# A change to a kernel

A Trainium2 kernel in raw Bass. Each change is traced through the code before it is run; then its result is given, and at the end why.

## The inputs

From the reference program:

~~~python
D_MODEL = 1024
BATCH = 1
SEQ = 256
DEPTH = 2
N_MIXERS = 2
N_HEADS = 8
HEAD_DIM = D_MODEL // N_HEADS
ATTN_WIDTH = N_HEADS * HEAD_DIM
BLOCK = 256
TOPK_BLOCKS = 3
QUERY_CHUNK = 32
CONV_WIDTH = 3
D_FF = int(math.ceil((8 * D_MODEL / 3) / 256) * 256)
N_ATTN_LAYERS = (DEPTH + 1) // 2
N_CONV_LAYERS = DEPTH // 2
EPS = 1e-6
N_A_LAYERS = DEPTH // 2
N_B_LAYERS = DEPTH - N_A_LAYERS
MIX_W = D_MODEL
MEM_LEN = 256
MEM_HEADS = 4
MEM_HEAD_DIM = 64
MEM_W = MEM_HEADS * MEM_HEAD_DIM
SEQ_MIX_W = MIX_W - MEM_W
HGRN_EXPAND = 128
HGRN_HEADS = SEQ_MIX_W // HGRN_EXPAND
HGRN_DK = HGRN_EXPAND
HGRN_DV = SEQ_MIX_W // HGRN_HEADS
HGRN_CHUNK = 64
SB_HEAD_DIM = 64
SB_HEADS = SEQ_MIX_W // SB_HEAD_DIM
SB_BLOCK = 128
A_IN_W = 4 * SEQ_MIX_W + MEM_W
B_IN_W = SEQ_MIX_W + MEM_W
N_GROUPS = 4
EXPERTS_PER_GROUP = 4
N_EXPERTS = N_GROUPS * EXPERTS_PER_GROUP
TOP_K_IN_GROUP = 2
D_EXPERT = 256
DEEPNORM_ALPHA = (2 * DEPTH) ** 0.25
DEEPNORM_BETA = (8 * DEPTH) ** -0.25
def setup_inputs(seed=0):
    out = dict(first_inputs(seed))
    for name, value in second_inputs(seed + 1).items():
        if name != "x":
            out[name + "_2"] = value
    return out
def setup_inputs(seed=0):
    import zlib
    import numpy as np
    out = dict(_drawn_inputs(seed))
    spreads = {}
    factors = {'norm_mix': 3.464,
     'norm_ffn': 4.515,
     'q_gain': 8.0,
     'k_gain': 8.0,
     'mem_2': 3.461,
     'a_gnorm_2': 8.0,
     'w_mem_kv_2': 2.999,
     'b_group_2': 8.0,
     'b_router_2': 8.0}
    for name, (base, spread) in spreads.items():
        noise = np.random.default_rng([zlib.crc32(name.encode()), seed]).standard_normal(out[name].shape)
        drawn = base * np.exp(spread * noise) if base else spread * noise
        out[name] = __import__('jax').numpy.asarray(drawn.astype(out[name].dtype))
    for name, factor in factors.items():
        out[name] = (out[name] * factor).astype(out[name].dtype)
    return out
~~~

## The kernel

This version passes the check below. Parts that the changes do not touch are left out, as marked.

~~~python
from contextlib import ExitStack, contextmanager
import concourse.bass as bass
from concourse import mybir
F32 = mybir.dt.float32
F32R = mybir.dt.float32r
U8 = mybir.dt.uint8
I32 = mybir.dt.int32
ALU = mybir.AluOpType
ACT = mybir.ActivationFunctionType
AX = mybir.AxisListType
P = 128
S = 256
TT = S // P
D = 1024
KT = D // P
NC = 512
UK = 4
RAW = 6
SPL = 3
# ... lines 20 to 22 left out
FW = 256
NFF = FF // FW
NEXP = 16
GRP = 4
NTILE = NEXP + GRP
MIX = 768
HG = MIX // P
SBH = MIX // 64
# ... lines 31 to 33 left out
class Count:
    def __init__(self, sem):
        self.sem, self.n, self.per, self.it = sem, 0, 0, None
    def value(self, ahead=0):
        return self.n + ahead if self.it is None else self.it * self.per + (self.n + ahead)
    def up(self, by=1):
        self.n += by
        return self.value()
@contextmanager
def looped(eng, times, counts):
# ... lines 44 to 46 left out
            c.per, c.it = per, it
        yield it
    for c, per in counts.items():
        assert c.n == base[c] + per, (c.sem, c.n, base[c], per)
# ... lines 51 to 57 stand in the diff
    return out
# ... lines 59 to 65 stand in the diff
    plan["end"] = at
    return plan
PLAN = stream_plan()
GBANK = (0, 1, 4, 5, 6, 7, 4, 5)
C_C, C_NMIX, C_NFFN, C_CONV, C_QG, C_KG, C_GN, C_BADA, C_LN = 0, 8, 24, 40, 64, 65, 66, 72, 168
NCOL = 232
def build(nc, A, out):
    ctx = ExitStack()
    with ctx:
# ... lines 75 to 79 left out
        wh = [sb(f"w_high{i}", [P, UK, NC], F32R) for i in range(SPL)]
        wl = [sb(f"w_low{i}", [P, UK, NC], F32R) for i in range(SPL)]
        xs = sb("x_rows", [P, TT, D])
        hh = sb("h_high", [P, KT, S], F32R)
        hl = sb("h_low", [P, KT, S], F32R)
        FT = sb("features", [P, 20, S])
# ... lines 86 to 88 left out
        tv = sb("rows", [P, TT, D])
        W = sb("scratch", [P, 41 * 256])
# ... lines 91 to 93 left out
        ident = sb("ident", [P, P])
# ... lines 95 to 135 left out
        ps = ctx.enter_context(nc.psum_tensor("ps", [P, 8, 512], F32))
# ... lines 137 to 149 left out
        l_split = sem("l_split")
        unit_used = sem("unit_used")
# ... lines 152 to 165 left out
        hh_ready = sem("hh_ready")
        h_ready = sem("h_ready")
        lin_evac = sem("lin_evac")
# ... lines 169 to 173 left out
        s_ready = sem("s_ready")
        nmax_ready = sem("nmax_ready")
        e_ready = sem("e_ready")
        p_ready = sem("p_ready")
        pt_ready = sem("pt_ready")
        pt_evac = sem("pt_evac")
        o_ready = sem("o_ready")
        oh_ready = sem("oh_ready")
        ol_ready = sem("ol_ready")
        l_ready = sem("l_ready")
        sp_ready = sem("sp_ready")
        rest_ready = sem("rest_ready")
        la_ready = sem("la_ready")
# ... lines 187 to 241 left out
        def ln_cols(kind, layer):
            o = C_LN + 32 * kind + 8 * layer
            return cols[:, o:o + 8], cols[:, o + 16:o + 24]
        def moba_wave(w):
            heads = []
            for h in (2 * w, 2 * w + 1):
                q, k, v = FT[:, h, :], FT[:, 8 + h, :], tv[:, :, h * P:(h + 1) * P]
                heads.append(dict(
# ... lines 250 to 256 stand in the diff
                r = slice(64 * a, 64 * a + 64)
                q, k = FT[r, 18 + w, :], mk[r, l, w, :]
                v = mv[:, l, :, 128 * w + 64 * a:128 * w + 64 * a + 64]
# ... lines 260 to 277 stand in the diff
        def out_of(w, m, banks):
            return ps[:, banks["outs"] + w % 2, 0:S * m["nb"]].rearrange("p (b t) -> p b t", t=S)
# ... lines 280 to 287 stand in the diff
        def turn_r(w):
            return (ah, al)[w % 2][:, :, P:S]
        def halves(x, m):
            return x.rearrange("p h (b c m) -> p (h b) c m", c=2, m=m)
# ... lines 292 to 309 left out
        def _(sp):
            xr = A["x"].rearrange("b (t p) d -> p (b t) d", p=P)
            wa = A["w_ada"][0].rearrange("(k p) n -> p k n", p=P)
# ... lines 313 to 316 left out
            sp.dma_start(cols[:, :], A["cols"]).then_inc(cols_loaded, 16)
# ... lines 318 to 327 left out
            hsp, lsp = Count(h_split), Count(l_split)
            n = [0]
            def load(src_a, src_b, dst_a, dst_b, j=0):
                u = n[0] + j
                slot = u % RAW
                if u >= RAW or hsp.it is not None:
                    sp.wait_ge(h_split, hsp.up())
                    sp.wait_ge(l_split, lsp.up())
                sp.dma_start(dst_a(raw[slot]), src_a).then_inc(raw_loaded[slot], 16)
                sp.dma_start(dst_b(raw[slot]), src_b).then_inc(raw_loaded[slot], 16)
            def columns(w, c0, width):
                v = w.rearrange("(k p) n -> p k n", p=P)
# ... lines 340 to 345 stand in the diff
                for q, k in enumerate((0, UK)):
                    load(g[:, k:k + UK, c0], u[:, k:k + UK, c0],
                         lambda r: r[:, :, 0:FW], lambda r: r[:, :, FW:2 * FW], j + q)
            def down(wd, c0, j):
                d = wd[c0, :].rearrange("(k p) (h n) -> p k h n", p=P, h=2)
                load(d[:, 0, :, :], d[:, 1, :, :], lambda r: r[:, 0:2, :], lambda r: r[:, 2:4, :], j)
# ... lines 352 to 413 left out
            for c in (2, 3, 4, 5, 0, 1):
                columns(A["w_in"][0], c * NC, NC)
            for c in range(2):
                columns(A["w_out"][0], c * NC, NC)
            dense_ffn(1)
            for l in range(DEPTH):
                columns(A["w_mem_kv_2"][l], 0, NC)
            for c0, w in ((0, 512), (512, 512), (1024, 512), (1536, 512), (2048, 256), (2304, 512), (2816, 512)):
                columns(A["a_w_in_2"][0], c0, w)
# ... lines 423 to 432 stand in the diff
            xrd = Count(x_ready)
            xrd.up(7)
            for t in range(TT):
# ... lines 436 to 439 left out
        def _(pool):
            used = Count(ada_used)
            def ada(layer, c0, c1):
                v = A["w_ada"][layer].rearrange("(k p) n -> p k n", p=P)
                def chunk(c):
                    for q in range(2):
                        pool.wait_ge(ada_used, used.up())
                        pool.dma_start(cring[:, q, :, :], v[:, q * UK:(q + 1) * UK, bass.ds(c * NC, NC)]) \
                            .then_inc(ada_loaded[q], 16)
                if layer == c0 == 0:
# ... lines 450 to 452 left out
                    c0 = 5
# ... lines 454 to 466 left out
            pool.dma_start(tv[:, :, :], A["mem_2"].rearrange("b (t p) d -> p (b t) d", p=P)).then_inc(mem_loaded, 16)
            pool.wait_ge(x_ready, xrd.up(2))
            olr = Count(ol_ready)
# ... lines 470 to 509 left out
        def _(act):
            step = Count(act_step)
            hsp, used = Count(h_split), Count(unit_used)
# ... lines 513 to 526 left out
            def ahead(upto):
                while n[0] < upto + SPL:
                    split()
                    n[0] += 1
            xt, v, hhr = Count(xt_ready), Count(v_ready), Count(hh_ready)
            rtr, xrd, x0r = Count(root_ready), Count(x_ready), Count(x0_ready)
            evac = Count(lin_evac)
# ... lines 534 to 593 left out
            lin = [0]
            def pair(b=0, e=2):
                return ps[:, 2 * (lin[0] % 2) + b:2 * (lin[0] % 2) + e, :]
            def chunk_ready(ph, c):
                ahead(PLAN[ph] + 2 * c + 1)
                act.wait_ge(unit_used, PLAN[ph] + 2 * c + 2)
# ... lines 600 to 609 left out
            nmx, er = Count(nmax_ready), Count(e_ready)
            ptr, pte = Count(pt_ready), Count(pt_evac)
            orr, ohr = Count(o_ready), Count(oh_ready)
            def head_out(src, dst):
                act.wait_ge(o_ready, orr.up())
                act.activation(dst, src, ACT.Copy).then_inc(oh_ready, 1)
                act.wait_ge(oh_ready, ohr.up())
            def exps(waves, banks, w):
                act.wait_ge(nmax_ready, nmx.up())
                for a in range(2):
                    for t, (c0, c1) in enumerate(waves[w]["spans"]):
                        c = 4 * (w % 2) + 2 * a + t
                        i = act.activation(prob(w)[:, a, c0:c1], score_banks(w, banks)[:, a, c0:c1], ACT.Exp,
                                           bias=st[:, 8 + c:9 + c], accum_out=st[:, 16 + c:17 + c])
                        if a == t == 1:
                            i.then_inc(e_ready, 1)
                            act.wait_ge(e_ready, er.up())
                        else:
                            i.then_inc(act_step, 1)
                            act.wait_ge(act_step, step.up())
            def heads(waves, banks, begun=0, between=None, after_exps=None):
                def turn_out(w):
                    act.wait_ge(pt_ready, ptr.up())
                    c = waves[w]["w"]
                    o = banks["turned"]
                    act.activation(turned(w, waves[w])[:, :, 0:c], ps[:, o:o + 2, 0:c], ACT.Copy).then_inc(pt_evac, 1)
                    act.wait_ge(pt_evac, pte.up())
# ... lines 637 to 648 left out
            for c in range(6):
# ... lines 650 to 653 left out
                if c < 4:
                    act.activation(FT[:, 4 * c:4 * c + 4, :].rearrange("p k t -> p (k t)"),
                                                  pair().rearrange("p a b -> p (a b)"), ACT.Copy).then_inc(act_step, 1)
# ... lines 657 to 659 left out
                    act.activation(sq, pair().rearrange("p a b -> p (a b)"), ACT.Square).then_inc(lin_evac, 1)
                    act.wait_ge(lin_evac, evac.up())
                else:
                    if c == 4:
                        qk_rs()
                    act.activation(tv[:, :, (c - 4) * NC:(c - 3) * NC], pair(), ACT.Copy).then_inc(lin_evac, 1)
                    act.wait_ge(lin_evac, evac.up())
                    if c == 4:
# ... lines 668 to 673 stand in the diff
            def norm_first(which, taken):
                rms_stats()
                transposed_mod(*mod(which), taken)
            wo("wo0")
# ... lines 678 to 680 left out
            def mem_part(g):
                act.wait_ge(mem_turned, mtn.up())
                act.activation(mem_h[:, 2 * g:2 * g + 2, :], ps[:, 3, :].rearrange("p (k t) -> p k t", k=2), ACT.Copy).then_inc(mem_high, 1)
            def ffn(ph, chunks, with_mem=False):
                def silu():
                    act.wait_ge(unit_used, used.up())
                    act.activation(Z[:, 0:512].rearrange("p (t n) -> p t n", t=2), ps[:, 0:2, 0:FW], ACT.Silu).then_inc(sil_ready, 1)
                    silr.up()
                def high():
                    act.wait_ge(at_ready, atr.up())
                    act.activation(ah[:, :, :], ps[:, 2, :].rearrange("p (k t) -> p k t", k=2), ACT.Copy).then_inc(ah_ready, 1)
                    ahr.up()
                def chunk(j):
                    high()
                    split(j)
                    silu()
                    split(j + 1, True)
                    split(j + 2)
# ... lines 699 to 755 left out
            def features(b0, nb, func, last=True, skip=0, scale=1.0):
                src = pair().rearrange("p a (b t) -> p (a b) t", t=S)[:, skip:skip + nb, :]
                act.activation(FT[:, b0:b0 + nb, :], src, func, scale=scale).then_inc(lin_evac if last else act_step, 1)
                act.wait_ge(lin_evac if last else act_step, (evac if last else step).up())
            def rows(c0, w):
                act.activation(tv[:, :, c0:c0 + w], pair()[:, :, 0:w], ACT.Copy).then_inc(lin_evac, 1)
                act.wait_ge(lin_evac, evac.up())
# ... lines 763 to 812 left out
            def root_logs(a):
                act.wait_ge(sq_sum, sqs.up())
                act.activation(two_heads(kd, a), ps[:, a, :].rearrange("p (b t) -> p b t", t=S), ACT.Ln, bias=eps_col[EPS],
                               scale=1.0 / P).then_inc(act_step, 1)
# ... lines 817 to 846 left out
            def moe(ph, scale, shift):
# ... lines 848 to 883 left out
                def over_in():
                    act.wait_ge(over_gathered, ovg.up())
                    act.activation(in_windows[:, GRP, :, :].rearrange("p k s -> p (k s)"),
                                   ps[:, 4:6, :].rearrange("p a c -> p (a c)"), ACT.Copy).then_inc(over_taken, 1)
                    act.wait_ge(over_taken, ovt.up())
                def turn_in(w):
                    act.activation(turn_r(w), sel_turned[:, w, :, :], ACT.Copy).then_inc(turn_high, 1)
                    thi.up()
                def y_part(h):
                    act.activation(window_h(hh, GRP)[:, 4 * h:4 * h + 4, :], ps[:, 2 + h, :].rearrange("p (k s) -> p k s", s=P),
                                   ACT.Copy).then_inc(y_high, 1)
                    yhi.up()
                def y_out(w):
                    act.wait_ge(unit_used, PLAN[ph] + 3 * (GRP * w + GRP - 1) + 5)
                    act.activation(window_h(hh, w), ps[:, 2:4, :].rearrange("p a (k s) -> p (a k) s", s=P), ACT.Copy).then_inc(y_high, 1)
# ... lines 899 to 925 left out
                act.wait_ge(y_half, 1 if ph == "moe0" else 2)
                y_part(0)
                act.wait_ge(unit_used, PLAN[ph] + 3 * NTILE)
                y_part(1)
                sct.up()
            moe("moe0", *ln_cols(0, 0))
            ahead(PLAN["kv"])
            ln_stats()
# ... lines 934 to 960 stand in the diff
                act.wait_ge(s_ready, zr.up())
                act.activation(sb_buf(w), sb_scores(w), ACT.Abs).then_inc(act_step, 1)
                act.wait_ge(act_step, step.up())
            def sb_exp(w):
                act.activation(sb_buf(w), sb_buf(w), ACT.Exp, scale=-1.0).then_inc(act_step, 1)
                act.wait_ge(act_step, step.up())
# ... lines 967 to 994 stand in the diff
            ln_rest()
            act.wait_ge(x_ready, xrd.up())
            transposed_mod(*ln_cols(0, 1), 0)
# ... lines 998 to 1001 left out
        def _(dve):
            step = Count(dve_step)
            hsp, lsp = Count(h_split), Count(l_split)
# ... lines 1005 to 1007 left out
            def split(j=0):
# ... lines 1009 to 1013 left out
                dve.tensor_tensor(wl[u % SPL][:, :, 0:w], raw[u % RAW][:, :, 0:w],
                                             wh[u % SPL][:, :, 0:w].bitcast(F32), ALU.subtract).then_inc(l_split, 1)
                lsp.up()
            def ahead(upto):
                while n[0] < upto + SPL:
                    split()
                    n[0] += 1
            rtr, xrd, x0r = Count(root_ready), Count(x_ready), Count(x0_ready)
            xn, xt, v, hhr, hr = Count(xn_ready), Count(xt_ready), Count(v_ready), Count(hh_ready), Count(h_ready)
# ... lines 1023 to 1136 left out
            sr, nmx = Count(s_ready), Count(nmax_ready)
            er, pr, ohr, olr = Count(e_ready), Count(p_ready), Count(oh_ready), Count(ol_ready)
            def head_low(src, h, dst):
                dve.wait_ge(oh_ready, ohr.up())
                dve.tensor_tensor(dst, src, h.bitcast(F32), ALU.subtract).then_inc(ol_ready, 1)
                dve.wait_ge(ol_ready, olr.up())
            def maxima(waves, banks, w):
                dve.wait_ge(s_ready, sr.up())
                b, m = w % 2, waves[w]
                s = score_banks(w, banks)
                for t, (c0, c1) in enumerate(m["spans"]):
                    dve.tensor_reduce(
                        st[:, 8 + 4 * b + t:12 + 4 * b:2], s[:, :, c0:c1], AX.X, ALU.max, negate=True).then_inc(nmax_ready if t else dve_step, 1)
                    dve.wait_ge(nmax_ready if t else dve_step, (nmx if t else step).up())
            def probs(waves, w):
                dve.wait_ge(e_ready, er.up())
                b, m = w % 2, waves[w]
                dve.reciprocal(st[:, 24 + 4 * b:28 + 4 * b], st[:, 16 + 4 * b:20 + 4 * b]).then_inc(dve_step, 1)
                dve.wait_ge(dve_step, step.up())
                for t, (c0, c1) in enumerate(m["spans"]):
                    z = prob(w)[:, :, c0:c1]
                    r = st[:, 24 + 4 * b + t:28 + 4 * b:2].unsqueeze(2).to_broadcast([P, 2, c1 - c0])
                    dve.tensor_tensor(z, z, r, ALU.mult).then_inc(p_ready if t else dve_step, 1)
                    dve.wait_ge(p_ready if t else dve_step, (pr if t else step).up())
            def heads(waves, banks, begun=0, between=None, after_maxima=None, after_probs=None):
                for i in range(begun, len(waves) + 2):
                    if i < len(waves):
                        maxima(waves, banks, i)
                    if after_maxima:
                        after_maxima(i)
                    if 0 <= i - 1 < len(waves):
                        probs(waves, i - 1)
                    if after_probs:
                        after_probs(i)
                    if i >= 2:
                        m = waves[i - 2]
                        b = slice(m["blk"], m["blk"] + m["nb"])
                        head_low(out_of(i - 2, m, banks), hh[:, b, :], hl[:, b, :])
                    if between:
                        between(i)
# ... lines 1177 to 1250 left out
                def chunk(c, j, between=None):
                    low_part()
                    if between:
                        between()
                    split(j)
                    split(j + 1)
                    product(c)
                    split(j + 2)
# ... lines 1259 to 1573 left out
            def moe(ph):
                def window_in(w, ks=slice(0, KT)):
                    dve.wait_ge(window_high, whi.up())
                    dve.tensor_tensor(window_h(hl, w)[:, ks, :], in_windows[:, w, ks, :], window_h(hh, w)[:, ks, :].bitcast(F32),
                                      ALU.subtract).then_inc(window_ready, 1)
# ... lines 1579 to 1584 left out
                def low_part():
                    dve.wait_ge(ah_ready, ahr.up())
                    dve.tensor_tensor(al[:, :, 0:P], ps[:, 1, 0:S].rearrange("p (k s) -> p k s", k=2),
                                      ah[:, :, 0:P].bitcast(F32), ALU.subtract).then_inc(a_split, 1)
                    asp.up()
                def y_out(w):
                    dve.wait_ge(y_high, yhi.up())
                    dve.tensor_tensor(window_h(hl, w), ps[:, 2:4, :].rearrange("p a (k s) -> p (a k) s", s=P),
                                      window_h(hh, w).bitcast(F32), ALU.subtract).then_inc(y_low, 1)
# ... lines 1594 to 1619 left out
                for h in range(2):
                    dve.wait_ge(y_high, yhi.up())
                    dve.tensor_tensor(window_h(hl, GRP)[:, 4 * h:4 * h + 4, :], ps[:, 2 + h, :].rearrange("p (k s) -> p k s", s=P),
                                      window_h(hh, GRP)[:, 4 * h:4 * h + 4, :].bitcast(F32), ALU.subtract).then_inc(y_low, 1)
                    ylo.up()
            router_low()
            wo("wo1")
            post_norm("moe0")
            transposed_mod(*ln_cols(0, 0))
# ... lines 1629 to 1639 stand in the diff
                nb = sb_buf(w)
                diagonal = nb.rearrange("p a (c t) -> p a c t", c=3)[:, :, 0:3:2, :]
                dve.wait_ge(l_ready, lr.up())
                dve.scalar_tensor_tensor(nb, sb_scores(w), 0.0, nb, ALU.max, ALU.add).then_inc(dve_step, 1)
                dve.wait_ge(dve_step, step.up())
                dve.tensor_tensor(diagonal, diagonal, mstrict[:, 0:P].unsqueeze(1).unsqueeze(1).to_broadcast([P, 2, 2, P]),
                                  ALU.mult).then_inc(sp_ready, 1)
                dve.wait_ge(sp_ready, spr.up())
            def sb_logs(w):
                dve.wait_ge(rest_ready, rr.up())
# ... lines 1650 to 1657 stand in the diff
                if i < SBH // 2:
                    sb_soft(i)
# ... lines 1660 to 1666 stand in the diff
            transposed_mod(*ln_cols(0, 1))
            moe("moe1")
            post_norm("end", last=True)
        @block.tensor
        def _(pe):
            lsp, used = Count(l_split), Count(unit_used)
            n = [0]
            def mm3(o, h1, l1, h2, l2, start, stop):
                pe.matmul(o, h1, h2, start=start, stop=False, skip_group_check=True)
                pe.matmul(o, h1, l2, start=False, stop=False, skip_group_check=True)
                return pe.matmul(o, l1, h2, start=False, stop=stop, skip_group_check=True)
            def unit_rows(u, bank, k0, w, first, last, rows0=False, fresh=()):
                pe.wait_ge(l_split, lsp.up())
                for t in range(TT):
                    for k in range(UK):
                        tok = slice(t * P, (t + 1) * P)
                        if t == 0 and k in fresh:
                            pe.wait_ge(ol_ready, olr.up())
# ... lines 1685 to 1690 left out
                i.then_inc(unit_used, 1)
# ... lines 1692 to 1695 left out
            def unit_features(u, b0, nb, k0, first, last, fresh=False, x=(hh, hl)):
                for b in range(nb):
                    o = ps[:, b0 + b // 2, (b % 2) * S:(b % 2 + 1) * S]
                    for k in range(UK):
                        bank_of_h(fresh and b == 0, k)
                        c0 = 0
                        cs = slice(c0 + b * P, c0 + (b + 1) * P)
                        i = mm3(o, wh[u % SPL][:, k, cs], wl[u % SPL][:, k, cs], x[0][:, k0 + k, :], x[1][:, k0 + k, :],
                                first and k == 0 and b % 2 == 0, last and k == UK - 1)
                return i
            evac, r0r = Count(lin_evac), Count(row0_ready)
            lin = [0]
            def chunk(kind, w=NC, fresh=False, between=None):
                if lin[0] >= 2:
                    pe.wait_ge(lin_evac, evac.up())
                pair = 2 * (lin[0] % 2)
                for q in range(2):
                    if kind == "rows":
                        unit_rows(n[0], lambda t: ps[:, pair + t, :], UK * q, w, q == 0, q == 1)
                    else:
                        pe.wait_ge(l_split, lsp.up())
                        unit_features(n[0], pair, w // P, UK * q, q == 0, q == 1, fresh).then_inc(unit_used, 1)
                        used.up()
                    n[0] += 1
                    if between and q == 0:
                        between()
# ... lines 1722 to 1730 stand in the diff
            xn, xt = Count(xn_ready), Count(xt_ready)
            def transposes(src):
                for g in range(4):
                    for k in range(2):
                        for t in range(TT):
                            c = (2 * g + k) * P
                            i = pe.transpose(ps[:, 4 + g, k * S + t * P:k * S + (t + 1) * P], src[:, t, c:c + P], ident[:, :])
# ... lines 1738 to 1796 left out
            sr, er, pr = Count(s_ready), Count(e_ready), Count(p_ready)
            ptr, pte, orr = Count(pt_ready), Count(pt_evac), Count(o_ready)
            def scores(waves, banks, w):
                if w >= 2:
                    pe.wait_ge(e_ready, er.up())
                for a, m in enumerate(waves[w]["heads"]):
                    bank = score_banks(w, banks)[:, a, :]
                    for c0, c1, x, y in m["scores"]:
                        i = pe.matmul(bank[:, c0:c1], x, y, start=True, stop=not m["masked"], skip_group_check=True)
                        if m["masked"]:
                            i = pe.matmul(bank[:, c1 - P:c1], ident[:, :], mcausal[:, :], start=False, stop=True,
                                          skip_group_check=True)
                i.then_inc(s_ready, 1)
                sr.up()
            def heads(waves, banks, begun=0, after_scores=None):
                def turn(w):
                    pe.wait_ge(p_ready, pr.up())
                    if w:
                        pe.wait_ge(pt_evac, pte.value(1))
# ... lines 1816 to 1818 left out
                    i.then_inc(pt_ready, 1)
                    ptr.up()
                def outs(w):
                    pe.wait_ge(pt_evac, pte.up())
                    if w >= 2:
                        pe.wait_ge(ol_ready, olr.up())
                    rows = waves[w]["rows"]
# ... lines 1826 to 1831 left out
                    i.then_inc(o_ready, 1)
                    orr.up()
                for i in range(1 if begun else 0, len(waves) + 2):
                    if begun <= i < len(waves):
                        scores(waves, banks, i)
                    if after_scores:
                        after_scores(i)
                    if 0 <= i - 1 < len(waves):
                        turn(i - 1)
# ... lines 1841 to 1846 stand in the diff
                scores(MOBA, EARLY_BANKS, 1)
            for c in range(6):
                chunk("features" if c < 4 else "rows", fresh=c == 0, between=second_scores if c == 5 else None)
                if 1 <= c <= 4:
                    pe.wait_ge(lin_evac, c)
# ... lines 1852 to 1862 left out
            pe.wait_ge(lin_evac, 6)
            pe.wait_ge(normed, nrm.up())
            heads(MOBA, EARLY_BANKS, 2)
            pe.wait_ge(ol_ready, olr.up(2))
# ... lines 1867 to 1886 left out
            def ffn(ph, chunks, fresh=True, before_last=None, with_mem=False):
                def gate_up(j, fresh=False):
                    for q in range(2):
                        pe.wait_ge(l_split, lsp.up())
                        u = n[0] + j + q
                        for t in range(TT):
                            for k in range(UK):
                                bank_of_h(fresh and t == 0, k)
                                tok = slice(t * P, (t + 1) * P)
# ... lines 1896 to 1907 left out
                def down(j, first, last):
# ... lines 1909 to 1911 left out
                    for t in range(TT):
                        for k in range(2):
                            tok = slice(t * P, (t + 1) * P)
# ... lines 1915 to 2072 left out
            def router():
                keep_busy(8, 0)
                pe.wait_ge(rw_low, rwlr.up())
                for t in range(TT):
                    tok = slice(t * P, (t + 1) * P)
                    for k in range(KT):
                        bank_of_h(t == 0, k)
                        pe.matmul(ps[:, 3, 40 * t:40 * t + 40], hh[:, k, tok], rwr[:, k, :], start=k == 0, stop=False, skip_group_check=True)
                        i = pe.matmul(ps[:, 3, 40 * t:40 * t + 20], hl[:, k, tok], rwh[:, k, :], start=False, stop=k == KT - 1,
                                      skip_group_check=True)
# ... lines 2083 to 2089 left out
            def moe(applied):
# ... lines 2091 to 2169 left out
                def down(c):
                    first, last = c % GRP == 0, c % GRP == GRP - 1
                    pe.wait_ge(a_split, asp.up())
                    pe.wait_ge(l_split, lsp.up())
# ... lines 2174 to 2184 left out
                    i.then_inc(unit_used, 1)
# ... lines 2186 to 2214 left out
                    if c and c % GRP == 0:
                        scatter(c // GRP - 1)
                scatter(GRP)
            after_norm(5, 10)
# ... lines 2219 to 2236 stand in the diff
                    r, bank = slice(64 * a, 64 * a + 64), sb_scores(w)[:, a, :]
                    q, k = FT[r, w, :], FT[r, 6 + w, :]
                    pe.matmul(bank[:, 0:S], k[:, 0:P], q[:, :], start=True, stop=False, skip_group_check=True)
                    j = pe.matmul(bank[:, S:S + P], k[:, P:S], q[:, P:S], start=False, stop=False, skip_group_check=True)
                j.then_inc(s_ready, 1)
                sr.up()
            def sb_rest(w):
                pe.wait_ge(sp_ready, spr.up())
                for a in range(2):
                    bank, nb = sb_scores(w)[:, a, :], sb_buf(w)[:, a, :]
                    pe.matmul(bank[:, 0:S], ntri[:, :], nb[:, 0:S], start=False, stop=False, skip_group_check=True)
                    pe.matmul(bank[:, P:S], nones, nb[:, S:S + P], start=False, stop=False, skip_group_check=True)
                    j = pe.matmul(bank[:, S:S + P], ntri[:, :], nb[:, S:S + P], start=False, stop=True, skip_group_check=True)
                j.then_inc(rest_ready, 1)
                rr.up()
            def sb_outs(w):
                pe.wait_ge(a_ready, ar.up())
                if w >= 2:
# ... lines 2255 to 2277 stand in the diff
_INS = ["x", "w_ada", "b_ada", "w_qkv", "w_o", "w_in", "w_out", "w_gate_up", "w_down", "mem_2", "a_w_in_2", "b_w_in_2",
        "w_kv_shared_2", "w_mem_kv_2", "w_o_2", "ln_mix_g_2", "ln_mix_b_2", "ln_ffn_g_2", "ln_ffn_b_2", "w_group_2",
        "b_group_2", "w_router_2", "b_router_2", "w_gate_2", "w_up_2", "w_down_2"]
def kernel(**inputs):
# ... lines 2282 to 2307 left out
    A = {name: nc.dram_tensor(f"in_{name}", a.shape, _mybir.dt.from_np(a.dtype), kind="ExternalInput").ap()
# ... lines 2309 to 2313 left out
~~~

## The check

Each version is built for the chip and then run in the instruction-level simulator with its race detector on. The run must end, and the outputs must be finite and agree with the reference within bounds. A version can fail by a data race, a semaphore race, a deadlock, NaN or inf, wrong values, a read of memory that it has not written, or a refusal by the build. The simulator fills memory that was never written with NaN and refuses most reads of bytes that still belong to an earlier tile.

## Change 1, to the kernel above

~~~diff
--- before.py
+++ after.py
@@ -51,7 +51,7 @@
         c.n, c.per, c.it = base[c] + per * times, 0, None
 def narrow_units():
     out = {}
-    for name, ws in (("a_in", (512, 512, 512, 512, 256, 512, 512)), ("kv", (512, 256, 512, 256))):
+    for name, ws in (("a_in", (512, 512, 512, 512, 256, 512, 512)),):
         for i, w in enumerate(ws):
             if w < NC:
                 out[PLAN[name] + 2 * i] = out[PLAN[name] + 2 * i + 1] = w
@@ -59,7 +59,7 @@
 def stream_plan():
     at, plan = 0, {}
     for name, units in (("qkv", 12), ("wo0", 4), ("ffn0", 3 * NFF), ("win", 12), ("wout", 4), ("ffn1", 3 * NFF),
-                        ("mem", 4), ("a_in", 14), ("wo1", 4), ("moe0", 3 * NTILE), ("kv", 8), ("b_in", 4),
+                        ("mem", 4), ("a_in", 14), ("wo1", 4), ("moe0", 3 * NTILE), ("kv", 10),
                         ("wo2", 4), ("moe1", 3 * NTILE)):
         plan[name] = at
         at += units
@@ -250,7 +250,7 @@
                     scores=((0, P, q[:, 0:P], k[:, 0:P]), (P, 3 * P, q[:, P:S], k[:, 0:S])),
                     masked=(0, 2 * P), outs=((0, S, v[:, 0, :], 0), (P, S, v[:, 1, :], 2 * P))))
             return dict(heads=heads, w=3 * P, spans=((0, P), (P, 3 * P)), turns=((0, 0), (P, P), (2 * P, 2 * P)),
-                        blk=2 * w, nb=2, rows=P, turned=16 * 256)
+                        blk=2 * w, nb=2, rows=P, turned=[W[:, o * 256:o * 256 + 1024].rearrange("p (a c) -> p a c", a=2) for o in (16, 20)])
         def mem_wave(l, w):
             heads = []
             for a in range(2):
@@ -260,18 +260,22 @@
                 heads.append(dict(
                     scores=((0, S, q[:, 0:P], k), (S, 2 * S, q[:, P:S], k)), masked=(),
                     outs=((0, S, v[:, 0, :], 0), (0, S, v[:, 1, :], 2 * P))))
+            first = 16 if l else 24
+            places = [W[:, o * 256:o * 256 + 1024].rearrange("p (a c) -> p a c", a=2) for o in (first, first + 4)]
             return dict(heads=heads, w=4 * P, spans=((0, S), (S, 2 * S)),
                         turns=((0, 0), (P, 2 * P), (2 * P, P), (3 * P, 3 * P)), blk=HG + w, nb=1, rows=64,
-                        turned=(16 if l else 24) * 256)
+                        turned=places)
         MOBA = [moba_wave(w) for w in range(HEADS // 2)]
         MEM = [[mem_wave(l, w) for w in range(2)] for l in range(2)]
         def prob(w):
             return Z[:, (w % 2) * 1024:(w % 2 + 1) * 1024].rearrange("p (a c) -> p a c", a=2)
         def turned(w, m):
-            o = m["turned"] + (w % 2) * 1024
-            return W[:, o:o + 1024].rearrange("p (a c) -> p a c", a=2)
+            return m["turned"][w % 2]
         LATE_BANKS = dict(scores=(0, 2), turned=4, outs=6)
         EARLY_BANKS = dict(scores=(6, 4), turned=0, outs=2)
+        MEM_BANKS = dict(scores=(4, 6))
+        def mem_out(w):
+            return ps[:, 4 + 2 * w:5 + 2 * w, 0:S]
         def score_banks(w, banks):
             o = banks["scores"][w % 2]
             return ps[:, o:o + 2, :]
@@ -280,8 +284,10 @@
         def sb_buf(w):
             x = FT[:, :, :].rearrange("p k t -> p (k t)")[:, 3072 + (w % 4) * 768:] if w % 4 < 2 else Z[:, (w % 4 - 2) * 1024:]
             return x[:, 0:768].rearrange("p (a c) -> p a c", a=2)
+        def sb_out(w):
+            return ps[:, w % 2, 0:S]
         def sb_scores(w):
-            o = (0, 2, 6)[w % 3]
+            o = (4, 6, 2)[w % 3]
             return ps[:, o:o + 2, 0:384]
         def window_h(x, w):
             return x[:, :, (w % 2) * P:(w % 2 + 1) * P]
@@ -340,6 +346,12 @@
                 for k in (0, UK):
                     load(v[:, k:k + 2, c0:c0 + width], v[:, k + 2:k + 4, c0:c0 + width],
                          lambda r: r[:, 0:2, 0:width], lambda r: r[:, 2:4, 0:width])
+                    n[0] += 1
+            def two_columns(wa, c0, wb, c1):
+                va, vb = (w.rearrange("(k p) n -> p k n", p=P) for w in (wa, wb))
+                for k in (0, UK):
+                    load(va[:, k:k + UK, c0:c0 + FW], vb[:, k:k + UK, c1:c1 + FW],
+                         lambda r: r[:, :, 0:FW], lambda r: r[:, :, FW:2 * FW])
                     n[0] += 1
             def gate_up(wg, wu, c0, j):
                 g, u = (w.rearrange("(k p) n -> p k n", p=P) for w in (wg, wu))
@@ -423,10 +435,12 @@
             for c in range(2):
                 columns(A["w_o_2"][0], c * NC, NC)
             moe(0)
-            for c0, w in ((0, 512), (512, 256), (768, 512), (1280, 256)):
-                columns(A["w_kv_shared_2"], c0, w)
-            for c in range(2):
-                columns(A["b_w_in_2"][0], c * NC, NC)
+            w_kv, w_q = A["w_kv_shared_2"], A["b_w_in_2"][0]
+            two_columns(w_q, MIX, w_kv, NC)
+            columns(w_kv, 0, NC)
+            columns(w_q, 0, NC)
+            two_columns(w_q, NC, w_kv, MIX + NC)
+            columns(w_kv, MIX, NC)
             for c in range(2):
                 columns(A["w_o_2"][1], c * NC, NC)
             moe(1)
@@ -668,6 +682,10 @@
                         exps(MOBA, EARLY_BANKS, 0)
                 lin[0] += 1
             heads(MOBA, EARLY_BANKS, 2, lambda i: i == 3 and ahead(PLAN["wo0"]))
+            def mem_turn_out(l, w):
+                act.wait_ge(pt_ready, ptr.up())
+                act.activation(turned(w, MEM[l][w]), ps[:, 4 + 2 * w:6 + 2 * w, :], ACT.Copy).then_inc(pt_evac, 1)
+                act.wait_ge(pt_evac, pte.up())
             def wo(ph):
                 ahead(PLAN[ph] + 1)
                 ahead(PLAN[ph] + 4)
@@ -934,27 +952,8 @@
             ln_rest()
             act.wait_ge(x_ready, xrd.up())
             transposed_mod(*ln_cols(1, 0), 0)
-            for c in range(4):
-                chunk_ready("kv", c)
-                if c == 0:
-                    features(6, 4, ACT.Copy)
-                elif c == 1:
-                    features(10, 2, ACT.Copy)
-                elif c == 2:
-                    rows(0, 512)
-                else:
-                    rows(512, 256)
-                lin[0] += 1
-            for c in range(2):
-                chunk_ready("b_in", c)
-                if c == 0:
-                    features(0, 4, ACT.Copy, scale=64 ** -0.5)
-                else:
-                    features(4, 2, ACT.Copy, last=False, scale=64 ** -0.5)
-                    features(18, 2, ACT.Copy, skip=2, scale=64 ** -0.5)
-                lin[0] += 1
-            ahead(PLAN["wo2"])
-            act.preload_act_table_set("natural_log_exp_and_others")
+            def kv_done(c):
+                act.wait_ge(unit_used, PLAN["kv"] + 2 * c + 2)
             zr, lr, lar, ar = Count(s_ready), Count(l_ready), Count(la_ready), Count(a_ready)
             zr.n = len(MOBA) + len(MEM[0]) + len(MEM[1])
             def sb_abs(w):
@@ -967,28 +966,58 @@
             def sb_log(w):
                 act.activation(sb_buf(w), sb_buf(w), ACT.Ln, bias=1.0).then_inc(l_ready, 1)
                 act.wait_ge(l_ready, lr.up())
-            def first_scores(i):
-                if i == 1:
-                    sb_abs(0)
-                    sb_exp(0)
-                if i == 2:
-                    sb_log(0)
-                if i == 3:
-                    sb_abs(1)
-                    sb_exp(1)
-                    sb_log(1)
-            heads(MEM[1], LATE_BANKS, after_exps=first_scores)
+            def sb_softplus(w):
+                sb_abs(w)
+                sb_exp(w)
+                sb_log(w)
+            chunk_ready("kv", 0)
+            features(18, 2, ACT.Copy, last=False, scale=64 ** -0.5)
+            features(10, 2, ACT.Copy, skip=2)
+            lin[0] += 1
+            act.preload_act_table_set("natural_log_exp_and_others")
+            ahead(PLAN["kv"] + 3)
+            exps(MEM[1], MEM_BANKS, 0)
+            exps(MEM[1], MEM_BANKS, 1)
+            kv_done(1)
+            features(6, 4, ACT.Copy)
+            lin[0] += 1
+            ahead(PLAN["kv"] + 4)
+            mem_turn_out(1, 0)
+            ahead(PLAN["kv"] + 5)
+            kv_done(2)
+            features(0, 4, ACT.Copy, scale=64 ** -0.5)
+            lin[0] += 1
+            mem_turn_out(1, 1)
+            ahead(PLAN["kv"] + 6)
+            head_out(mem_out(0), FT[:, 18:19, :])
+            ahead(PLAN["kv"] + 7)
+            kv_done(3)
+            features(4, 2, ACT.Copy, last=False, scale=64 ** -0.5)
+            act.activation(tv[:, :, 512:768], pair(1, 2).rearrange("p a (t n) -> p (a t) n", t=TT), ACT.Copy).then_inc(lin_evac, 1)
+            act.wait_ge(lin_evac, evac.up())
+            lin[0] += 1
+            head_out(mem_out(1), FT[:, 19:20, :])
+            ahead(PLAN["kv"] + 8)
+            sb_softplus(0)
+            ahead(PLAN["kv"] + 9)
+            sb_softplus(1)
+            kv_done(4)
+            rows(0, 512)
+            lin[0] += 1
             for i in range(2, SBH // 2 + 3):
                 if i < SBH // 2:
-                    sb_abs(i)
-                    sb_exp(i)
-                    sb_log(i)
+                    sb_softplus(i)
                 if i - 2 < SBH // 2:
                     act.wait_ge(la_ready, lar.up())
                     act.activation(sb_buf(i - 2), sb_buf(i - 2), ACT.Exp).then_inc(a_ready, 1)
                     act.wait_ge(a_ready, ar.up())
                 if i >= 3:
-                    head_out(ps[:, 4 + (i - 3) % 2, 0:S], hh[:, i - 3, :])
+                    head_out(sb_out(i - 3), hh[:, i - 3, :])
+                if i == 5:
+                    act.activation(hh[:, HG:HG + 2, :], FT[:, 18:20, :], ACT.Copy).then_inc(hh_ready, 1)
+                    hhr.up()
+                if i == 6:
+                    ahead(PLAN["wo2"])
             router_high(336)
             ahead(PLAN["wo2"] + 3)
             ln_stats()
@@ -1629,11 +1658,6 @@
             moe("moe0")
             post_norm("kv")
             transposed_mod(*ln_cols(1, 0))
-            for c in range(4):
-                ahead(PLAN["kv"] + 2 * c + 1)
-            for c in range(2):
-                ahead(PLAN["b_in"] + 2 * c + 1)
-            ahead(PLAN["wo2"] - 1)
             lr, spr = Count(l_ready), Count(sp_ready)
             rr, lar = Count(rest_ready), Count(la_ready)
             def sb_soft(w):
@@ -1650,8 +1674,16 @@
                 dve.scalar_tensor_tensor(sb_buf(w), sb_scores(w), 0.0, nstrict.unsqueeze(1).to_broadcast([P, 2, 384]),
                                          ALU.min, ALU.add).then_inc(la_ready, 1)
                 dve.wait_ge(la_ready, lar.up())
-            heads(MEM[1], LATE_BANKS, after_maxima=lambda i: i == 1 and ahead(PLAN["wo2"]),
-                  after_probs=lambda i: i == 2 and sb_soft(0))
+            ahead(PLAN["kv"] + 2)
+            maxima(MEM[1], MEM_BANKS, 0)
+            maxima(MEM[1], MEM_BANKS, 1)
+            ahead(PLAN["kv"] + 3)
+            probs(MEM[1], 0)
+            probs(MEM[1], 1)
+            ohr.up(2)
+            ahead(PLAN["kv"] + 8)
+            sb_soft(0)
+            ahead(PLAN["kv"] + 9)
             sb_soft(1)
             sb_logs(0)
             for i in range(2, SBH // 2 + 3):
@@ -1660,7 +1692,12 @@
                 if i - 1 < SBH // 2:
                     sb_logs(i - 1)
                 if i >= 3:
-                    head_low(ps[:, 4 + (i - 3) % 2, 0:S], hh[:, i - 3, :], hl[:, i - 3, :])
+                    head_low(sb_out(i - 3), hh[:, i - 3, :], hl[:, i - 3, :])
+                if i == 6:
+                    dve.wait_ge(hh_ready, hhr.up())
+                    dve.tensor_tensor(hl[:, HG:HG + 2, :], FT[:, 18:20, :], hh[:, HG:HG + 2, :].bitcast(F32), ALU.subtract).then_inc(ol_ready, 1)
+                    dve.wait_ge(ol_ready, olr.up())
+                    ahead(PLAN["wo2"])
             router_low()
             wo("wo2")
             post_norm("moe1")
@@ -1722,9 +1759,9 @@
                 lin[0] += 1
             hr, xrd = Count(h_ready), Count(x_ready)
             olr = Count(ol_ready)
-            def out_rows(fresh=False):
+            def out_rows(fresh=False, begun=False):
                 for c in range(2):
-                    for q in range(2):
+                    for q in range(1 if begun and c == 0 else 0, 2):
                         unit_rows(n[0], lambda t: ps[:, 4 + 2 * t + c, :], UK * q, NC, q == 0, q == 1, c == q == 1,
                                   ((0,) if q else (0, 2)) if fresh and c == 0 else ())
                         n[0] += 1
@@ -1841,6 +1878,57 @@
                     if i >= 2:
                         outs(i - 2)
                 er.n += 2
+            def mem_scores(l, evacuated):
+                pe.wait_ge(lin_evac, evacuated)
+                for w in range(2):
+                    for a, m in enumerate(MEM[l][w]["heads"]):
+                        for c0, c1, x, y in m["scores"]:
+                            i = pe.matmul(ps[:, 4 + 2 * w + a, c0:c1], x, y, start=True, stop=True, skip_group_check=True)
+                    i.then_inc(s_ready, 1)
+                    sr.up()
+                er.up(2)
+            def mem_turns(l, w):
+                pe.wait_ge(p_ready, pr.up())
+                for a in range(2):
+                    for x, y in MEM[l][w]["turns"]:
+                        i = pe.transpose(ps[:, 4 + 2 * w + a, y:y + P], prob(w)[:, a, x:x + P], ident[:, :])
+                i.then_inc(pt_ready, 1)
+                ptr.up()
+            def mem_outs(l, w):
+                pe.wait_ge(pt_evac, pte.up())
+                for a, m in enumerate(MEM[l][w]["heads"]):
+                    for q, (t0, t1, val, c0) in enumerate(m["outs"]):
+                        i = pe.matmul(ps[64 * a:64 * a + 64, 4 + 2 * w, t0:t1], val, turned(w, MEM[l][w])[:, a, c0:c0 + t1 - t0],
+                                      start=q == 0, stop=q == 1, skip_group_check=True)
+                i.then_inc(o_ready, 1)
+                orr.up()
+            def mixed_chunk(pair, after_unit):
+                pe.wait_ge(lin_evac, evac.up())
+                for q in range(2):
+                    pe.wait_ge(l_split, lsp.up())
+                    unit_features(n[0], pair, 2, UK * q, q == 0, q == 1)
+                    for t in range(TT):
+                        for k in range(UK):
+                            tok = slice(t * P, (t + 1) * P)
+                            i = mm3(ps[:, pair + 1, t * S:(t + 1) * S], hh[:, UK * q + k, tok], hl[:, UK * q + k, tok],
+                                    wh[n[0] % SPL][:, k, 256:512], wl[n[0] % SPL][:, k, 256:512],
+                                    q == 0 and k == 0 and t == 0, q == 1 and k == UK - 1)
+                    i.then_inc(unit_used, 1)
+                    used.up()
+                    n[0] += 1
+                    after_unit(q)
+                lin[0] += 1
+            def half_rows(bank, k0, t, first, last):
+                if t == 0:
+                    pe.wait_ge(l_split, lsp.up())
+                u, tok = n[0] % SPL, slice(t * P, (t + 1) * P)
+                for k in range(UK):
+                    i = mm3(bank, hh[:, k0 + k, tok], hl[:, k0 + k, tok], wh[u][:, k, :], wl[u][:, k, :],
+                            first and k == 0, last and k == UK - 1)
+                if t:
+                    i.then_inc(unit_used, 1)
+                    used.up()
+                    n[0] += 1
             nrm = Count(normed)
             def second_scores():
                 pe.wait_ge(rs_ready, rsr.up())
@@ -2219,18 +2307,13 @@
             router()
             moe(1)
             after_norm(6, 18)
-            for c, (kind, w) in enumerate((("features", 512), ("features", 256), ("rows", 512), ("rows", 256))):
-                chunk(kind, w, c == 0)
-            for c in range(2):
-                chunk("features")
-            pe.wait_ge(lin_evac, lin[0])
             rr, spr, ar = Count(rest_ready), Count(sp_ready), Count(a_ready)
             lar = Count(la_ready)
             def sb_products(w):
                 if w < 2:
-                    pe.wait_ge(e_ready, er.value(w + 1))
+                    pe.wait_ge(oh_ready, len(MOBA) + len(MEM[0]) + w + 1)
                 elif w == 2:
-                    pe.wait_ge(ol_ready, olr.up(2))
+                    pe.wait_ge(lin_evac, lin[0])
                 else:
                     pe.wait_ge(la_ready, lar.up())
                 for a in range(2):
@@ -2255,23 +2338,39 @@
                     pe.wait_ge(ol_ready, olr.up())
                 for a in range(2):
                     h, nb = 2 * w + a, sb_buf(w)[:, a, :]
-                    o = ps[64 * a:64 * a + 64, 4 + w % 2, 0:S]
+                    o = sb_out(w)[64 * a:64 * a + 64, :]
                     pe.matmul(o, tv[:, 0, 64 * h:64 * h + 64], nb[:, 0:S], start=True, stop=False, skip_group_check=True)
                     j = pe.matmul(o[:, P:S], tv[:, 1, 64 * h:64 * h + 64], nb[:, S:S + P], start=False, stop=True,
                                   skip_group_check=True)
                 j.then_inc(o_ready, 1)
                 orr.up()
-            heads(MEM[1], LATE_BANKS, after_scores=lambda i: 1 <= i <= 2 and sb_products(i - 1))
+            chunk("features", fresh=True)
+            chunk("features", between=lambda: mem_scores(1, 22))
+            chunk("features", between=lambda: mem_turns(1, 0))
+            mem_turns(1, 1)
+            mixed_chunk(0, lambda w: mem_outs(1, w))
+            sb_products(0)
+            pe.wait_ge(lin_evac, evac.up())
+            for t in range(TT):
+                half_rows(ps[:, 2 + t, :], 0, t, True, False)
+            sb_products(1)
             sb_rest(0)
+            for t in range(TT):
+                half_rows(ps[:, 2 + t, :], UK, t, False, True)
+            lin[0] += 1
             sb_products(2)
             for i in range(2, SBH // 2 + 2):
-                if i + 1 < SBH // 2:
-                    sb_products(i + 1)
+                if 2 < i < SBH // 2 + 1:
+                    sb_products(i)
                 if i - 1 < SBH // 2:
                     sb_rest(i - 1)
+                if i == SBH // 2 + 1:
+                    pe.wait_ge(ol_ready, olr.up())
+                    half_rows(ps[:, 4, :], 0, 0, True, False)
                 sb_outs(i - 2)
-            pe.wait_ge(ol_ready, olr.up(2))
-            out_rows()
+            half_rows(ps[:, 6, :], 0, 1, True, False)
+            pe.wait_ge(ol_ready, olr.up(3))
+            out_rows(begun=True)
             after_norm(7, 10)
             router()
             moe(3)
~~~

### Trace

1. Hunks in order.
 - `narrow_units`/`stream_plan`: `kv` becomes 10 full-width units; `b_in` goes; `wo2` now starts 10 units after `kv`'s start, two earlier than before.
 - `moba_wave`, `mem_wave`, `turned`: a list of W views replaces an offset.
 - `MEM_BANKS`, `mem_out`: banks 4 to 7 for the memory attention.
 - `sb_out`: banks 0 and 1; `sb_scores`: (4,5), (6,7), (2,3).
 - SP: `two_columns` and a new load order.
 - ACT: `mem_turn_out`, a hand-ordered kv section, `hh_ready` at i == 5, `ahead` at i == 6.
 - DVE: `heads(MEM[1])` removed; maxima, probs, `ohr.up(2)`; one `ol_ready` at i == 6.
 - PE: `out_rows(begun)`, `mem_*`, `mixed_chunk`, `half_rows`, a new kv order, new `ol_ready` waits.

2. Stream units. SP loads two_columns 2, kv 2, q 2, two_columns 2, kv 2: ten. PE consumes three `chunk` calls (6), `mixed_chunk` (2) and two `half_rows` pairs (2, with `n[0] += 1` only `if t`): ten. The plan and the use agree. `two_columns` fills `r[:, :, 0:FW]` and `r[:, :, FW:2 * FW]`, so all 512 columns of each unit are written.

3. Parity of `lin`. The earlier chunks are 6 (qkv), 6 (win), 2 (mem), 7 (a_in), giving 21. The first kv chunk uses pair 2, then 0, then 2; the mixed chunk has lin 24 and pair 0, matching `mixed_chunk(0, ...)`; the fifth has lin 25, banks 2 and 3, matching `ps[:, 2 + t, :]`. `mem_scores(1, 22)` waits for the 22nd evacuation, which is the first kv chunk's `features(10, 2, ...)`; FT 18 and 19 were written and waited for just before on ACT.

4. Are the memory-attention banks safe? Scores go to 4+2w+a and ACT's exps read them; turns overwrite after `p_ready`, which follows `e_ready`; `mem_turn_out` reads both banks; `mem_outs` waits for `pt_evac` before writing bank 4+2w. Each reuse has a wait. `head_out(mem_out(0), FT[:, 18:19, :])` overwrites queries that PE had finished reading before `s_ready`.

5. Stick-breaking banks. `sb_products(0)` writes banks 4 and 5 and waits for `oh_ready` at 4 + 2 + 1 = 7; if MOBA and MEM[0] are the only earlier users (the left-out lines would show others), this is ACT's read of bank 4. Bank 5 was read by the earlier `mem_turn_out`. `sb_products(1)` waits for 8, covering 6 and 7. `sb_products(2)` takes banks 2 and 3 after `lin_evac` >= 26, the `rows(0, 512)` evacuation. `sb_outs(0)` and (1) use banks 0 and 1, evacuated at 24 and 25 at latest. Later products wait for `la_ready`, w = 3 for logs(0), the last reader of banks 4 and 5. This closes.

6. The out projection's early half. At i == SBH // 2 + 1 = 7, `half_rows(ps[:, 4, :], 0, 0, True, False)` writes bank 4. Its last user is scores(3), read by `sb_logs(3)`; `sb_outs(4)` at i = 6 waited for `a_ready` of wave 4, later than that log on DVE. Bank 6 held scores(4), covered by the same wait. `out_rows(begun=True)` starts c = 0 at q = 1 on banks 4 and 6, with k 4 to 7. The halves fit.

7. Count `ol_ready` on DVE, relative to its value B at the start of layer b's attention. The old text had `heads(MEM[1], ...)`, whose `head_low` calls gave 2, then six from the SB loop: B+8. The new text removes those two. The DVE loop runs i = 2 to 8: `head_low` at i = 3, 4, 5, 6, 7, 8 gives six; at i == 6 one `tensor_tensor` for both memory blocks gives one. `ohr.up(2)` only moves a counter for `oh_ready`. The total is B+7, in the order low(0), low(1), low(2), low(3), memory, low(4), low(5).

8. Count the waits on PE, with the counter at base C.
 - `sb_outs(w)` waits `if w >= 2`, one step each: i = 4, 5, 6 take C+1, C+2, C+3.
 - At i = 7, `pe.wait_ge(ol_ready, olr.up())` takes C+4, which is low(3): hl blocks 0 to 3 are ready, as needed.
 - Then `sb_outs(5)` takes C+5, the memory increment.
 - After the loop, `pe.wait_ge(ol_ready, olr.up(3))` takes C+8.

 The old `sb_products(2)` used to take `olr.up(2)`; that line is gone, and the old end was C+2+4+2 = C+8.

9. Can C be smaller than B, so that C+8 is reachable? In the old code the end wait C+8 had to be at most B+8, so C <= B. Old `sb_products(2)` wrote banks 6 and 7, the old outs banks of MEM[1], after waiting for C+2; DVE's `head_low(1)` reads bank 7 and its finish is B+2. Other waits before it were `sb_rest(0)`'s `sp_ready`, which DVE raises in `after_probs` at i = 2, before `head_low(0)`. With C = B−1 the old wait would have left `head_low(1)` unordered against that PE write, which the race detector rejects; the given version passes. So C = B, and nothing in this change alters `ol_ready` before layer b: `out_rows`'s `fresh` waits are unchanged and MEM[0] is not touched.

10. Does any later increment supply the eighth? After its loop DVE runs `router_low()` and `wo("wo2")`, then `post_norm("moe1")`, which needs the out projection's result. PE issues that projection only after the B+8 wait. `out_rows(begun=True)` passes `fresh` as false, so its units hold no more `ol_ready` waits. The printed increments of `ol_ready` are `head_low` and the new one at i == 6; an increment past these would have to stand in left-out code of this layer. The semaphore stops at B+7 and PE waits for ever.

11. Remaining places, briefly. ACT raises `hh_ready` at i == 5 and counts it; DVE counts it with `hhr.up()`. Blocks 6 and 7 are whole: FT 18 and 19 hold both heads on all 128 partitions. The i == 6 splits reuse the slot of unit kv+9, which PE released before `sb_products(2)`. The VectorE subtract at i == 6 reads SBUF tensors only, on the same partitions. No earlier fault appears.

12. Weighing: bank reuse in steps 4 to 6 closes by its waits, with only the `oh_ready` base resting on left-out lines. The `ol_ready` total is certain on every schedule: seven increments against a wait for eight before the last out projection. The forecast is that PE stalls there, DVE and ACT stall behind it, and the run does not end.

Verdict before the run: it deadlocks (chance of passing: 5 in 100).

### Result

The version failed with a data race.

~~~text
RaceCondition: Single-core race (core 0)
WRITE(features) without proper synchronization with prior op READ(features) which is PE instruction #5817, but this WRITE is only synchronized with PE instructions through #5812.
Prior Instruction I-10754 :  PE Matmult wait:S[la_ready]>=4 out=[dt.float32@ps_set+2048:[[4096, 128], [1, 256]]] in=[dt.float32@features_set+1536:[[5120, 64], [1, 256]], dt.float32@features_set+3072:[[5120, 64], [1, 128]]] start_tensor_calc=True stop_tensor_calc=False tile_size=(64, 128) tile_position=(0, 0) 
Current Instruction I-4603 : DVE TensorScalarPtr wait:S[rest_ready]>=5 out=[dt.float32@features_set+3072:[[5120, 128], [1, 768]]] in=[dt.float32@ps_set+3072:[[4096, 128], [512, 2], [1, 384]], 0, dt.float32@scratch_set+6144:[[10496, 128], [0, 2], [1, 384]]] op0=AluOpType.min reverse0=False op1=AluOpType.add reverse1=False apply_transpose=False is_tensor_scalar_addr=False is_scalar_tensor_tensor=True is_tensor_tensor_scan=False negate_second_output=False  update:S[la_ready]++1
~~~

## Trying a fix

`SBH // 2` is 6, but `if 2 < i < SBH // 2 + 1` also calls `sb_products(6)`. That seventh wave reads q at `FT[r, 6, :]` and k at `FT[r, 12, :]`: PE's `features_set+1536` and `+3072`. It writes bank 4, `ps_set+2048`, after its fourth wait, `la_ready>=4`. Block 12 begins `sb_buf(4)`, which DVE's `sb_logs(4)` writes after `rest_ready>=5`, raised before that extra PE read. The old bound was `i + 1 < SBH // 2`. The loop must issue only waves 3 to 5; more synchronisation would keep a meaningless product. The same section also overcounts `ol_ready`: DVE adds seven, while PE waits four in `sb_outs`, one at i == 7, then `olr.up(3)`, eight. The final step must be two, as steps 7 to 9 count.

~~~diff
--- before.py
+++ after.py
@@ -2361,5 +2361,5 @@
             sb_products(2)
             for i in range(2, SBH // 2 + 2):
-                if 2 < i < SBH // 2 + 1:
+                if 2 < i < SBH // 2:
                     sb_products(i)
                 if i - 1 < SBH // 2:
@@ -2370,5 +2370,5 @@
                 sb_outs(i - 2)
             half_rows(ps[:, 6, :], 0, 1, True, False)
-            pe.wait_ge(ol_ready, olr.up(3))
+            pe.wait_ge(ol_ready, olr.up(2))
             out_rows(begun=True)
             after_norm(7, 10)
~~~

No seventh wave remains, so no PE read of block 12 follows `rest_ready` 5. The last `ol_ready` wait becomes base plus seven, exactly the total that ends with `head_low` of wave 5, so it neither stalls nor passes early. The early half in banks 4 and 6 still follows `a_ready` of wave 4. The main risk is a base for `ol_ready` that left-out lines make different, or a later fault never reached. Chance of passing: 83 in 100.

The patched version passed the check.

The run confirms both hunks together; `olr.up(2)` was not tested alone, and the patched version was not run on a chip. The patch cures both faults and gives up no part of the change. "no PE read of block 12 follows `rest_ready` 5" is false: `sb_outs(4)` reads `sb_buf(4)`, ordered by `a_ready`. Nor "must" the final step be two; an earlier wait could balance it. `sb_outs(5)` still waits for the memory increment, which it does not need.

## Why change 1 failed

A guard on issued waves has to stop at the last one. The old `if i + 1 < SBH // 2: sb_products(i + 1)` did, so no key read reached a live `sb_buf`.

This race alone would corrupt no output on a chip: wave 6's scores are never read, and the next products in banks 4 and 5 begin with start=True.

For `ol_ready`, as for any counted wait, the count must be reachable by increments that do not themselves depend on that wait.

The trace in hindsight. Step 5 failed. It closed "Later products wait for `la_ready`, w = 3 for logs(0)" after one trip and assumed that the new guard stopped at wave 5; it was not run through to i = 6. Its "24 and 25" is also off, without harm: the mixed chunk fills banks 0 and 1 last, both are evacuated by the 25th `lin_evac`, and the wait for 26 covers that. Step 6 repeats the slip: bank 4's last user before `half_rows` is wave 6, not scores(3). Step 11's "No earlier fault appears" and step 12's ranking are false in consequence.

The counts of steps 7 to 9 hold up. In step 10 only "PE issues that projection only after the B+8 wait" is too strong, since the early `half_rows` of step 6 come before that wait. The patched version asks for seven at the end. The deadlock was not run, because the race lies earlier in the program than that wait; on a chip it would hang.

To carry over. When a change re-indexes a software-pipelined loop, run the new guard through its last trip and compare the set of waves issued with the old set; an extra wave can index a live buffer that no wait protects.
